# Two-layer block: feed-forward, attention, convolution and pooling mixer, second feed-forward

A Trainium2 kernel in raw Bass, and a series of changes to it. Each change is traced through the code, then its result is given.

Each of two layers runs a gated feed-forward, a mixer (prefill attention, paged cache attention, convolution, pooling) and a second feed-forward, with 156 weight units per layer. SP loads the units into six `raw` slots, ACT and DVE split each into `w_hi` and `w_lo` in three slots, and PE forms every product with a unit as three matmuls into PSUM. ACT copies and activates, DVE scales and subtracts, and Pool multiplies gate by up, loads cache pages and forms the pooling sums. One semaphore per event orders the engines: `says` raises it, and `wait` asks for the layer's base, an index and the start-up count held in `FIRST`. The `LA`, `LQ`, `gp`, `pp` and `osb` memsets each raise one such semaphore by one at the start.

## The inputs

The reference program's inputs, by name, type and shape:

~~~text
x_prompt: float32 [1, 256, 1024]
x_sample: float32 [8, 1, 1024]
cache_k: float32 [2, 80, 128, 2, 64]
cache_v: float32 [2, 80, 128, 2, 64]
cache_kidx: float32 [2, 80, 128, 64]
state_conv: float32 [2, 8, 30, 256]
state_pool: float32 [2, 8, 15, 256]
page_table: int32 [8, 8]
ffn1_norm_pre: float32 [2, 1024]
ffn1_w_gate: float32 [2, 1024, 2816]
ffn1_w_up: float32 [2, 1024, 2816]
ffn1_w_down: float32 [2, 2816, 1024]
ffn1_norm_post: float32 [2, 1024]
mix_norm_pre: float32 [2, 1024]
w_in: float32 [2, 1024, 1860]
conv_dw: float32 [2, 31, 256]
conv_dw_bias: float32 [2, 256]
conv_ln_gain: float32 [2, 256]
conv_ln_bias: float32 [2, 256]
conv_pw: float32 [2, 256, 256]
pool_w: float32 [2, 4, 64, 64]
pool_scale: float32 [2, 256]
w_out: float32 [2, 1024, 1024]
mix_norm_post: float32 [2, 1024]
ffn2_norm_pre: float32 [2, 1024]
ffn2_w_gate: float32 [2, 1024, 2816]
ffn2_w_up: float32 [2, 1024, 2816]
ffn2_w_down: float32 [2, 2816, 1024]
ffn2_norm_post: float32 [2, 1024]
~~~

## The kernel

This version passes the check below. Parts that the changes do not touch are left out, as marked.

~~~python
from contextlib import ExitStack
import numpy as np
import concourse.bass as bass
from concourse import mybir
F32, F32R, I32 = mybir.dt.float32, mybir.dt.float32r, mybir.dt.int32
AL = mybir.AluOpType
ACT = mybir.ActivationFunctionType
AX = mybir.AxisListType
D, DFF, DEPTH = 1024, 2816, 2
NP, NB = 256, 8
NT = NP + NB
KD, KF = D // 128, DFF // 128
HD, NH, IH = 64, 8, 4
PAGE, NPG = 128, 8
PAST = PAGE * NPG
TOPK_P, TOPK_S = 64, 256
CK, PB = 31, 15
EPS = 1e-6
SCALE = HD ** -0.5
U_FFN = 3 * KF
N_IN, N_OUT = 16, 8
U_MIX = U_FFN
U_FFN2 = U_MIX + N_IN + N_OUT
UNITS = U_FFN2 + U_FFN
RAW, SPLIT, KV = 6, 3, 4
TAIL = 2
PRE1, POST1, PREM, POSTM, PRE2, POST2, PRE1N = (8 * i for i in range(7))
DW = 56
DWB, LNG, LNB, PSC = DW + 2 * CK, DW + 2 * CK + 2, DW + 2 * CK + 4, DW + 2 * CK + 6
NPAR = PSC + 2
C_ID, C_PERM, C_DUP, C_DUPP, C_SWAP, C_ONE = (128 * i for i in range(6))
C_COS = 768
C_SIN = C_COS + NT
C_CNT = C_SIN + NT
C_CA0 = C_CNT + 2 * NT
C_CA1 = C_CA0 + 128
C_WIM = C_CA1 + 256
C_WXM = C_WIM + 32
NCONST = C_WXM + 64
DBG = 1
BIG = 1e30
TAKEN = -2e38
SIGNALS = dict(
    w_hi=UNITS, w_lo=UNITS, unit_done=UNITS,
    gs=2 * KF, silu=2 * KF, us=2 * KF, mid=2 * KF, h_hi=2 * KF, h_lo=2 * KF,
    y_done=14, y_out=24, sq_post=24, mm_post=24, rms_post=3, h_new=24,
# ... lines 47 to 52 left out
    o_shi=1, o_slo=1, dg=1,
    tanh=2, glu=2, conv=1, c_sum=1, c_cent=1, c_sq=1, c_var=1, c_rms=1, c_norm=1, c_silu=1,
    c_hi=1, c_lo=1, c_out=1, c_ohi=1, c_olo=1,
    pool_x=1, pool_y=1, pl_hi=1, pl_lo=1, pl_ohi=1, pl_olo=1,
    step=400, pstep=60, astep=40,
)
FIRST = dict(w_hi=2, w_lo=2, x_hi=8, x_lo=8, sq_pre=8, mm_pre=8, rms_pre=1, rstd=1,
             unit_done=1, gs=1, us=1, mid=1, h_lo=1)
def build(nc, xT, wts, par, cst, ptab, kT, vC, kxT, scT, spT,
          yT, okT, ovT, okiT, ocP, ocS, opP, opS):
    ctx = ExitStack()
    with ctx:
        at = [nc.sbuf_base + 64 - nc.sbuf_base % 64]
        def place(name, shape, dt, where=at):
            n = 4 * int(np.prod(shape[1:]))
            t = nc.alloc_sbuf_tensor_at(name, shape, dt, offset=where[0])
            where[0] += -(-n // 64) * 64
            assert where[0] <= nc.sbuf_usable_end, (name, where[0])
            return t
# ... lines 72 to 102 left out
        LA = place("LA", [128, NB, 64], F32)
        LQ = place("LQ", [128, 4, 32], F32)
# ... lines 105 to 114 left out
        X = place("X", [64, PAST + 1], F32, s1)
# ... lines 116 to 119 left out
        wk0 = place("wk0", [128, 128], F32, s2)
        vn = place("vn", [128, 2, 128], F32, s2)
        kiw = place("kiw", [128, NT], F32, s2)
        rd = place("rd", [32, PAST + 1], F32, s2)
        assert s2[0] <= s2_end
        bias_s = place("bias_s", [64, PAST + 1], F32)
        rtmp = place("rtmp", [128, 2, NT], F32)
        wi = place("wi", [128, 2, IH], F32)
        w4 = place("w4", [128, 32], F32)
        wx = place("wx", [32, 64], F32)
        kn = place("kn", [128, 4], F32)
        best = place("best", [128, 8], F32)
        best0 = place("best0", [128, 8], F32)
# ... lines 133 to 153 left out
        xp = place("xp", [128, 2, NT], F32, s_sq)
        pw = place("pw", [128, 2, NT], F32, s_sq)
        pa = place("pa", [128, PB + NP], F32)
        pb = place("pb", [128, PB + NP], F32)
        pl_hi = place("pl_hi", [128, 2, NT], F32R, s_sq)
        pl_lo = place("pl_lo", [128, 2, NT], F32R)
        if DBG: print("SBUF end", at[0], nc.sbuf_usable_end)
        assert s_kx[0] <= kx_end and s_gs[0] <= gs_end and s_sq[0] <= s_gs0
        PS = ctx.enter_context(nc.psum_tensor("PS", [128, 8, 512], F32))
        sem = {n: ctx.enter_context(nc.semaphore(n)) for n in SIGNALS}
        raw_full = [ctx.enter_context(nc.semaphore(f"raw_full{i}")) for i in range(RAW)]
        kv_full = [ctx.enter_context(nc.semaphore(f"kv_full{i}")) for i in range(KV)]
        setup, inputs, pars_full, kx_full, state_full, stored = (
            ctx.enter_context(nc.semaphore(n))
# ... lines 168 to 171 left out
        ones = con[:, C_ONE:C_ONE + 128]
        def says(name, ins, turns=1):
            made[name] = made.get(name, 0) + turns
            return ins.then_inc(sem[name], 1)
        def counted():
            for name, n in made.items():
                assert SIGNALS[name] == n, (name, n)
            made.clear()
        def wait(e, L, name, k):
            e.wait_ge(sem[name], L * SIGNALS[name] + (k + FIRST.get(name, 0)))
        ffn_loop = (KF - 1) // 3
        @block.sync
        def _(sp):
            for n in range(RAW):
                sp.dma_start(raw[:, n, :], wts[n]).then_inc(raw_full[n], 16)
            total = DEPTH * UNITS + TAIL
            turns = (total - RAW) // RAW
            with sp.Fori(0, turns) as i:
                for j in range(RAW):
                    sp.wait_ge(sem["w_hi"], i * RAW + (j + 1))
                    sp.wait_ge(sem["w_lo"], i * RAW + (j + 1))
                    sp.dma_start(raw[:, j, :], wts[bass.ds(i * RAW + (RAW + j), 1)].rearrange(
                        "a p n -> p (a n)")).then_inc(raw_full[j], 16)
            for n in range(RAW + turns * RAW, total):
                sp.wait_ge(sem["w_hi"], n - RAW + 1)
                sp.wait_ge(sem["w_lo"], n - RAW + 1)
                sp.dma_start(raw[:, n % RAW, :], wts[n]).then_inc(raw_full[n % RAW], 16)
        def raw_ready(e, L, u, i=0):
            e.wait_ge(raw_full[u % RAW], L * (16 * UNITS // RAW) + i * 16 + 16 * (u // RAW + 1))
        def split_free(e, L, u, i=0):
            wait(e, L, "unit_done", i * RAW + (u - SPLIT + 1))
        @block.scalar
        def _(act):
            def split(L, u, i=0, turns=1, first=False):
                raw_ready(act, L, u, i)
                if not first:
                    split_free(act, L, u, i)
                says("w_hi", act.activation(w_hi[:, u % SPLIT, :], raw[:, u % RAW, :], ACT.Copy), turns)
            def pre(L, k0, gain):
                for d in range(KD):
                    wait(act, L, "h_new", k0 + d + 1)
                    says("x_hi", act.activation(x_hi[:, d, :], h[:, d, :], ACT.Copy,
                                                scale=pars[:, gain + d:gain + d + 1]))
                    if d >= 4:
                        wait(act, L, "mm_pre", k0 + d - 3)
                    says("sq_pre", act.activation(sq_pre[:, d % 4, :], h[:, d, :], ACT.Square))
                wait(act, L, "mm_pre", k0 + KD)
                says("rms_pre", act.activation(rstd[:, :], PS[:, 7, 0:NT], ACT.Sqrt,
                                               scale=1.0 / D, bias=epsb[:, :]))
            def post(L, n, nxt):
                for d in range(KD):
                    if n == 1:
                        wait(act, L, "unit_done", U_MIX + N_IN + d + 1)
                    elif d < KD - 1:
                        wait(act, L, "y_done", 7 * (n // 2) + d + 1)
                    else:
                        wait(act, L, "unit_done", U_FFN if n == 0 else UNITS)
                    says("y_out", act.activation(y[:, d, :], PS[:, d, 0:NT], ACT.Copy))
                wait(act, L, "mm_post", 8 * n + 8)
                says("rms_post", act.activation(rstd_post[:, :], PS[:, 0, 0:NT], ACT.Sqrt,
                                                scale=1.0 / D, bias=epsb[:, :]))
                pre(L, 8 * n, nxt)
            def ffn(L, u0, f0):
                def silu(f, i=0, turns=1):
                    wait(act, L, "gs", i * 3 + (f0 + f + 1))
                    says("silu", act.activation(gs[:, f % 3, :], gs[:, f % 3, :], ACT.Silu), turns)
                def hi(f, k, i=0, turns=1):
                    wait(act, L, "mid", i * 3 + (f0 + f + 1))
                    out = h_hi[:, k, :] if isinstance(k, int) else h_hi[:, bass.ds(k, 1), :]
                    says("h_hi", act.activation(out, us[:, f % 3, :], ACT.Copy), turns)
                split(L, u0 + 2)
                silu(0)
                split(L, u0 + 3)
                with act.Fori(0, ffn_loop) as i:
                    for f in range(1, 4):
                        split(L, u0 + 2 * f + 2, i, ffn_loop)
                        silu(f, i, ffn_loop)
                        split(L, u0 + 2 * f + 3, i, ffn_loop)
                        hi(f - 1, i * 3 + (f - 1), i, ffn_loop)
                split(L, u0 + 46)
                hi(KF - 1, KF - 1)
                split(L, u0 + 47)
                with act.Fori(0, 3) as i:
                    for k in range(48, 54):
                        split(L, u0 + k, i, 3)
                split(L, u0 + 66)
                split(L, u0 + 67)
            def mixer(L):
                u0 = U_MIX
                def rope_ready():
                    pass
# ... lines 263 to 276 left out
                says("idx_dr", act.activation(rd[:, PAST:], PS[0:32, 6, 0:1], ACT.Relu, scale=SCALE))
                for m in range(9, 13):
                    split(L, u0 + m)
                for c in range(2):
                    wait(act, L, "chunk", 11 + 2 * c)
                    says("tanh", act.activation(cg[:, c, :], cg[:, c, :], ACT.Tanh, scale=0.5))
                    if c == 0:
                        split(L, u0 + 13)
                        split(L, u0 + 14)
                for m in range(15, 18):
                    split(L, u0 + m)
                def exps(j):
                    wait(act, L, "s_masked", j + 1)
                    for a in range(2):
                        for b, (lo, hi) in enumerate(((0, 256), (256, 384))):
                            t = sp_[:, j % 2, a, lo:hi]
                            ins = act.activation(t, t, ACT.Exp, scale=SCALE,
                                                 bias=spm[:, j % 2, 2 * a + b:2 * a + b + 1],
                                                 accum_out=sps[:, j % 2, 2 * a + b:2 * a + b + 1])
                    says("p_exp", ins)
# ... lines 297 to 312 left out
                says("p_stc", act.activation(pTs[:, :, :], PS[:, 7, :].rearrange(
                    "p (a b) -> p a b", a=NPG), ACT.Copy))
                wait(act, L, "v_used", NB)
                for q in range(4):
                    ins = act.activation(osb[32 * q:32 * q + 8, :, :], PS[32 * q:32 * q + 8, 2:4, 0:128], ACT.Copy)
# ... lines 318 to 329 left out
                wait(act, L, "c_silu", 1)
                says("c_hi", act.activation(cp_hi[:, :, :], cacc[:, :, :], ACT.Copy))
                wait(act, L, "pool_y", 1)
                says("pl_hi", act.activation(pl_hi[:, :, :], pw[:, :, :], ACT.Copy))
                wait(act, L, "c_out", 1)
                says("c_ohi", act.activation(h_hi[:, 0:2, :], PS[:, 4:6, 0:NT], ACT.Copy))
                wait(act, L, "unit_done", u0 + N_IN)
                for c in range(2):
                    ins = act.activation(h_hi[:, 2 + c, :], PS[:, 6 + c, 0:NT], ACT.Copy,
                                         scale=pars[:, PSC + c:PSC + c + 1])
                says("pl_ohi", ins)
                for m in range(18, 26):
                    split(L, u0 + m)
            act.wait_ge(inputs, 16 * 4)
            act.wait_ge(setup, 1)
            for u in range(2):
                act.wait_ge(raw_full[u], 16)
                act.activation(w_hi[:, u, :], raw[:, u, :], ACT.Copy).then_inc(sem["w_hi"], 1)
            for d in range(KD):
                act.activation(x_hi[:, d, :], h[:, d, :], ACT.Copy,
                               scale=pars[:, PRE1 + d:PRE1 + d + 1]).then_inc(sem["x_hi"], 1)
                if d >= 4:
                    act.wait_ge(sem["mm_pre"], d - 3)
                act.activation(sq_pre[:, d % 4, :], h[:, d, :], ACT.Square).then_inc(sem["sq_pre"], 1)
            act.wait_ge(sem["mm_pre"], KD)
            act.activation(rstd[:, :], PS[:, 7, 0:NT], ACT.Sqrt, scale=1.0 / D,
                           bias=epsb[:, :]).then_inc(sem["rms_pre"], 1)
            with act.Fori(0, DEPTH) as L:
                ffn(L, 0, 0)
# ... lines 359 to 365 left out
        def _(dve):
            tt, ts, stt = dve.tensor_tensor, dve.tensor_scalar, dve.scalar_tensor_tensor
            def split(L, u, i=0, turns=1):
                raw_ready(dve, L, u, i)
                split_free(dve, L, u, i)
                dve.wait_ge(sem["w_hi"], L * UNITS + i * RAW + (u + 1))
                says("w_lo", tt(w_lo[:, u % SPLIT, :], raw[:, u % RAW, :],
                                w_hi[:, u % SPLIT, :].bitcast(F32), AL.subtract), turns)
            def pre_lo(L, k, d, gain):
                wait(dve, L, "x_hi", k + d + 1)
                says("x_lo", stt(x_lo[:, d, :], h[:, d, :], pars[:, gain + d:gain + d + 1],
                                 x_hi[:, d, :].bitcast(F32), AL.mult, AL.subtract))
            def step(L, ins):
                says("step", ins)
                return made["step"]
            def after(L, k):
                wait(dve, L, "step", k)
            def post(L, n, gain, half, nxt):
                for d in range(KD):
                    wait(dve, L, "y_out", 8 * n + d + 1)
                    if d >= 4:
                        wait(dve, L, "mm_post", 8 * n + d - 3)
                    says("sq_post", tt(sq_post[:, d % 4, :], y[:, d, :], y[:, d, :], AL.mult))
                wait(dve, L, "rms_post", n + 1)
                after(L, step(L, dve.reciprocal(rstd_post[:, :], rstd_post[:, :])))
                scaled = []
                for d in range(KD + 2):
                    if d < KD:
                        scaled.append(step(L, stt(y[:, d, :], y[:, d, :], pars[:, gain + d:gain + d + 1],
                                                  rstd_post[:, :], AL.mult, AL.mult)))
                    if 0 < d <= KD:
                        after(L, scaled[d - 1])
                        says("h_new", stt(h[:, d - 1, :], y[:, d - 1, :], half, h[:, d - 1, :],
                                          AL.mult, AL.add))
                    if d > 1:
                        pre_lo(L, 8 * n, d - 2, nxt)
                wait(dve, L, "rms_pre", n + 1)
                says("rstd", dve.reciprocal(rstd[:, :], rstd[:, :]))
            def ffn(L, n, u0, f0):
                def gate(f, i=0, turns=1):
                    wait(dve, L, "unit_done", i * RAW + (u0 + 2 * f + 1))
                    if not isinstance(i, int):
                        wait(dve, L, "mid", i * 3 + (f0 + f - 2)) if f0 + f - 2 >= 0 and f > 2 else \
                            wait(dve, L, "mid", i * 3 + (f0 + max(f - 2, 0)))
                    says("gs", tt(gs[:, f % 3, :], PS[:, 2 * (f % 3), 0:NT], rstd[:, :], AL.mult), turns)
                def up(f, i=0, turns=1):
                    wait(dve, L, "unit_done", i * RAW + (u0 + 2 * f + 2))
                    wait(dve, L, "h_lo", i * 3 + (f0 + max(f - 2, 0)))
                    says("us", tt(us[:, f % 3, :], PS[:, 2 * (f % 3) + 1, 0:NT], rstd[:, :], AL.mult), turns)
                def lo(f, k, i=0, turns=1):
                    wait(dve, L, "h_hi", i * 3 + (f0 + f + 1))
                    if isinstance(k, int):
                        out, hi = h_lo[:, k, :], h_hi[:, k, :]
                    else:
                        out, hi = h_lo[:, bass.ds(k, 1), :], h_hi[:, bass.ds(k, 1), :]
                    says("h_lo", tt(out, us[:, f % 3, :], hi.bitcast(F32), AL.subtract), turns)
                split(L, u0 + 2)
                wait(dve, L, "rstd", n)
                gate(0)
                split(L, u0 + 3)
                up(0)
                with dve.Fori(0, ffn_loop) as i:
                    for f in range(1, 4):
                        split(L, u0 + 2 * f + 2, i, ffn_loop)
                        gate(f, i, ffn_loop)
                        split(L, u0 + 2 * f + 3, i, ffn_loop)
                        lo(f - 1, i * 3 + (f - 1), i, ffn_loop)
                        up(f, i, ffn_loop)
                split(L, u0 + 46)
                lo(KF - 1, KF - 1)
                split(L, u0 + 47)
                with dve.Fori(0, 3) as i:
                    for k in range(48, 54):
                        split(L, u0 + k, i, 3)
                split(L, u0 + 66)
                split(L, u0 + 67)
            def mixer(L):
                u0 = U_MIX
                perms, ropes = [0], [0]
                def chunk(m, *outs):
                    wait(dve, L, "unit_done", u0 + m + 1)
                    for n, (out, src, by) in enumerate(outs):
                        ins = stt(out, src, by[0], by[1], AL.mult, AL.mult)
                    says("chunk", ins)
                def plain(m, out):
                    chunk(m, (out, PS[:, m % 2, 0:NT], (1.0, rstd[:, :])))
                def rope(x, bank, own=None):
                    perms[0] += 1
                    wait(dve, L, "perm", perms[0])
                    tmp = rtmp[:, ropes[0] % 2, :]
                    if ropes[0] >= 2:
                        wait(dve, L, "rope", ropes[0] - 1)
                    tt(tmp, PS[:, bank, 0:NT], con[:, C_SIN:C_SIN + NT], AL.mult)
                    b = step(L, tt(x, x if own is None else own, con[:, C_COS:C_COS + NT], AL.mult))
                    after(L, b)
                    ropes[0] += 1
                    says("rope", tt(x, x, tmp, AL.add))
                split(L, u0 + 2)
                wait(dve, L, "rstd", 1)
                plain(0, qi[:, 0, :])
                split(L, u0 + 3)
                plain(1, qi[:, 1, :])
                split(L, u0 + 4)
# ... lines 469 to 518 left out
                rope(aq[:, 2, :], 2)
                split(L, u0 + 11)
                half_ = 0.5
                plain_cv = lambda m, c: chunk(m, (cv[:, c, :], PS[:, m % 2, 0:NT], (half_, rstd[:, :])))
                plain_cv(9, 0)
                rope(aq[:, 3, :], 3)
                wait(dve, L, "rope", 8)
                flat = LA[:, :, :].rearrange("p a b -> p (a b)")
                for j in range(4):
                    ins = dve.tensor_copy(flat[0:64, j * NB:j * NB + 456:65], aq[0:64, j, NP:])
                    ins = dve.tensor_copy(flat[64:128, (4 + j) * NB:(4 + j) * NB + 456:65], aq[64:128, j, NP:])
                says("la", ins)
                split(L, u0 + 12)
# ... lines 532 to 534 left out
                def glu(c):
                    wait(dve, L, "tanh", c + 1)
                    if c == 0:
                        dve.wait_ge(state_full, L * 32 + 32)
                    stt(gp[:, c, CK - 1:], cg[:, c, 0:NP], 1.0, cv[:, c, 0:NP], AL.add, AL.mult)
                    says("glu", stt(stc[:, c, :, CK - 1], cg[:, c, NP:], 1.0, cv[:, c, NP:], AL.add, AL.mult))
                glu(0)
                split(L, u0 + 14)
                plain(12, cg[:, 1, :])
                split(L, u0 + 15)
                glu(1)
                for c in range(2):
                    wait(dve, L, "unit_done", u0 + 13 + c + 1)
                    p = PS[:, (13 + c) % 2, 0:NT]
                    tt(pp[:, c, PB:], p[:, 0:NP], rstd[:, 0:NP], AL.mult)
                    tt(stp[:, c, :, PB], p[:, NP:], rstd[:, NP:], AL.mult)
                    says("chunk", tt(xp[:, c, :], p, rstd[:, :], AL.mult))
                    split(L, u0 + 16 + c)
                wait(dve, L, "chunk", 15)
# ... lines 554 to 586 left out
                def norm(j):
                    wait(dve, L, "p_exp", j + 1)
                    after(L, step(L, dve.reciprocal(sps[:, j % 2, :], sps[:, j % 2, :])))
                    for a in range(2):
                        for b, (lo, hi) in enumerate(((0, 256), (256, 384))):
                            t = sp_[:, j % 2, a, lo:hi]
                            ins = ts(t, t, sps[:, j % 2, 2 * a + b:2 * a + b + 1], None, AL.mult)
                    says("p_norm", ins)
# ... lines 595 to 667 left out
                for c in range(2):
                    ins = stt(h_lo[:, 2 + c, :], PS[:, 6 + c, 0:NT], pars[:, PSC + c:PSC + c + 1],
                              h_hi[:, 2 + c, :].bitcast(F32), AL.mult, AL.subtract)
                says("pl_olo", ins)
                for m in range(18, 26):
                    split(L, u0 + m)
            for t, name in ((LA, "unit_done"), (LQ, "gs"), (gp, "us"), (pp, "mid"), (osb, "h_lo")):
                flat = t[:].rearrange("p a b -> p (a b)")
                dve.memset(flat, 0.0).then_inc(sem[name], 1)
            dve.memset(epsb[:, :], EPS).then_inc(setup, 1)
            dve.wait_ge(inputs, 16 * 4)
            for u in range(2):
                dve.wait_ge(raw_full[u], 16)
                dve.wait_ge(sem["w_hi"], u + 1)
                tt(w_lo[:, u, :], raw[:, u, :], w_hi[:, u, :].bitcast(F32), AL.subtract).then_inc(sem["w_lo"], 1)
            for d in range(KD):
                dve.wait_ge(sem["x_hi"], d + 1)
                stt(x_lo[:, d, :], h[:, d, :], pars[:, PRE1 + d:PRE1 + d + 1],
                    x_hi[:, d, :].bitcast(F32), AL.mult, AL.subtract).then_inc(sem["x_lo"], 1)
            dve.wait_ge(sem["rms_pre"], 1)
            dve.reciprocal(rstd[:, :], rstd[:, :]).then_inc(sem["rstd"], 1)
            with dve.Fori(0, DEPTH) as L:
                ffn(L, 0, 0, 0)
# ... lines 691 to 700 left out
        def _(pe):
            def three(out, w, cols, hi, lo, start, stop):
                pe.matmul(out, w_hi[:, w, cols], hi, start=start, stop=False)
                pe.matmul(out, w_hi[:, w, cols], lo, start=False, stop=False)
                return pe.matmul(out, w_lo[:, w, cols], hi, start=False, stop=stop)
            def split_ready(L, u, i=0):
                pe.wait_ge(sem["w_lo"], L * UNITS + i * RAW + (u + 1))
            def col(k):
                return slice(128 * k, 128 * k + 128)
            def rows_by_k(out, u, xh, xl, each=None):
                for k in range(KD):
                    if each is not None:
                        each(k)
                    ins = three(out, u % SPLIT, col(k), xh[:, k, :], xl[:, k, :], k == 0, k == KD - 1)
                return ins
            def sums(L, n, sq, name, done, bank, each=None):
                for d in range(KD):
                    wait(pe, L, name, 8 * n + d + 1)
                    says(done, pe.matmul(PS[:, bank, 0:NT], ones, sq[:, d % 4, :],
                                         start=(d == 0), stop=(d == KD - 1)))
            def norms(L, n):
                sums(L, n, sq_post, "sq_post", "mm_post", 0)
                sums(L, n, sq_pre, "sq_pre", "mm_pre", 7)
            def ffn(L, n, u0, f0):
                def gate_up(f, i=0, turns=1, each=None):
                    for part in range(2):
                        u = u0 + 2 * f + part
                        split_ready(L, u, i)
                        if not isinstance(i, int):
                            wait(pe, L, ("gs", "us")[part], i * 3 + (f0 + max(f - 2, 0)))
                        ins = rows_by_k(PS[:, 2 * (f % 3) + part, 0:NT], u, x_hi, x_lo,
                                        each if part == 0 else None)
                        says("unit_done", ins, turns)
                def down(k, at_k, i=0, turns=1, order=range(KD), before={}, start=False, stop=False):
                    u = u0 + 2 * KF + k
                    split_ready(L, u, i)
                    wait(pe, L, "h_lo", i * 6 + (f0 + k + 1))
                    hi, lo = (t[:, at_k, :] if isinstance(at_k, int) else t[:, bass.ds(at_k, 1), :]
                              for t in (h_hi, h_lo))
                    for d in order:
                        if d in before:
                            wait(pe, L, "us", before[d])
                        ins = three(PS[:, d, 0:NT], u % SPLIT, col(d), hi, lo, start, stop)
                        if stop and d < KD - 1:
                            says("y_done", ins)
                    says("unit_done", ins, turns)
                gate_up(0, each=lambda k: wait(pe, L, "x_lo", 8 * (n - 1) + k + 1))
                with pe.Fori(0, ffn_loop) as i:
                    for f in range(1, 4):
                        gate_up(f, i, ffn_loop)
                down(0, 0, order=(6, 7, 2, 3, 4, 5, 0, 1), start=True,
                     before={2: f0 + 20, 4: f0 + 21, 0: f0 + 22})
                with pe.Fori(0, 3) as i:
                    for k in range(1, 7):
                        down(k, i * 6 + k, i, 3)
                for k in range(19, KF):
                    down(k, k, stop=(k == KF - 1))
            def mixer(L):
                u0 = U_MIX
                def unit(m, each=None):
                    split_ready(L, u0 + m)
                    if m >= 2:
                        wait(pe, L, "chunk", m - 1)
                    says("unit_done", rows_by_k(PS[:, m % 2, 0:NT], u0 + m, x_hi, x_lo, each))
                def perm(m, x, bank, which=C_PERM):
                    wait(pe, L, "chunk", m + 1)
                    return pe.matmul(PS[:, bank, 0:NT], con[:, which:which + 128], x, start=True, stop=True)
                unit(0, each=lambda k: wait(pe, L, "x_lo", k + 1))
                unit(1)
                unit(2)
# ... lines 771 to 779 left out
                says("perm", perm(3, ak[:, :], 7))
                wait(pe, L, "rope", 1)
                wait(pe, L, "wi_mask", 1)
                says("wi_x", pe.matmul(PS[0:32, 2, 0:64], w4[:, :], con[:, C_ONE:C_ONE + 64], start=True, stop=True))
                wait(pe, L, "rope", 2)
                for c in range(2):
                    ins = pe.matmul(PS[:, 3, NB * c:NB * c + NB], con[:, C_SWAP:C_SWAP + 128], qi[:, c, NP:],
                                    start=True, stop=True)
                says("swap", ins)
                unit(5)
                wait(pe, L, "rope", 3)
                wait(pe, L, "wi_w", 1)
                for hf in range(2):
# ... lines 793 to 796 left out
                    says("idx_p", ins)
                wait(pe, L, "rope", 4)
                for hf in range(2):
                    rows = slice(64 * hf, 64 * hf + 64)
# ... lines 801 to 809 left out
                says("perm", perm(5, aq[:, 0, :], 2))
                pe.wait_ge(kx_full, L * (16 * NB * NPG) + 16 * NB * NPG)
                for c in range(2):
                    wait(pe, L, "idx_relu", c + 1)
# ... lines 814 to 827 left out
                unit(8)
                wait(pe, L, "rope", 5)
                says("perm", perm(7, aq[:, 2, :], 2))
                unit(9)
# ... lines 832 to 835 left out
                def scores(j):
                    if j == 0:
                        wait(pe, L, "rope", 8)
                        wait(pe, L, "idx_x", 1)
                    if j >= 2:
# ... lines 841 to 875 left out
                for b in range(NB):
                    pe.wait_ge(kv_full[b % KV], L * 512 + 128 * (b // KV + 1))
                    for c in range(2):
                        ins = pe.matmul(PS[0:64, 4 + c, :], LA[:, b, :], kv[:, b % KV, 512 * c:512 * c + 512],
# ... lines 880 to 892 left out
                for b in range(NB):
                    pe.wait_ge(kv_full[b % KV], L * 512 + 256 + 128 * (b // KV + 1))
                    q = 32 * (b % 4)
                    for c in range(NPG):
# ... lines 897 to 927 left out
                wait(pe, L, "c_olo", 1)
                wait(pe, L, "pl_olo", 1)
                for o in range(KD):
                    split_ready(L, u0 + N_IN + o)
                    ins = rows_by_k(PS[:, o, 0:NT], u0 + N_IN + o, h_hi, h_lo)
                    says("unit_done", ins)
            pe.wait_ge(inputs, 16 * 4)
            for d in range(KD):
                pe.wait_ge(sem["sq_pre"], d + 1)
                pe.matmul(PS[:, 7, 0:NT], ones, sq_pre[:, d % 4, :], start=(d == 0),
                          stop=(d == KD - 1)).then_inc(sem["mm_pre"], 1)
            with pe.Fori(0, DEPTH) as L:
                ffn(L, 0, 0, 0)
# ... lines 941 to 947 left out
        def _(pool):
            def pstep(L, ins):
                says("pstep", ins)
                wait(pool, L, "pstep", made["pstep"])
            def ffn(L, f0):
                def mid(f, i=0, turns=1):
                    wait(pool, L, "silu", i * 3 + (f0 + f + 1))
                    wait(pool, L, "us", i * 3 + (f0 + f + 1))
                    says("mid", pool.tensor_tensor(us[:, f % 3, :], gs[:, f % 3, :], us[:, f % 3, :], AL.mult), turns)
                mid(0)
                with pool.Fori(0, ffn_loop) as i:
                    for f in range(1, 4):
                        mid(f, i, ffn_loop)
            def page(n):
                return pool.value_load(tab[0:1, bass.ds(n, 1)], min_val=0, max_val=kT.shape[1] - 1)
            def cache(L, b, src, free=None):
                with pool.Fori(0, NPG) as g:
                    if free is not None:
                        wait(pool, L, *free)
                    pg = page(g + b * NPG)
                    pool.dma_start(kv[:, b % KV, bass.ds(g * PAGE, PAGE)],
                                   src[bass.ds(L, 1), bass.ds(pg, 1)].rearrange("a b p n -> (a b p) n")) \
                        .then_inc(kv_full[b % KV], 16)
            pool.dma_start(h[:, :, :], xT).then_inc(inputs, 16)
            pool.dma_start(pars[:, :], par[0]).then_inc(inputs, 16)
            pool.dma_start(con[:, :], cst).then_inc(inputs, 16)
            pool.dma_start(tab[:, :], ptab).then_inc(inputs, 16)
            pool.wait_ge(inputs, 64)
            pool.wait_ge(setup, 1)
            with pool.Fori(0, DEPTH) as L:
                pool.dma_start(stc[:, :, :, 0:CK - 1], scT[bass.ds(L, 1)].rearrange("a p c b k -> p (a c) b k")) \
                    .then_inc(state_full, 16)
                pool.dma_start(stp[:, :, :, 0:PB], spT[bass.ds(L, 1)].rearrange("a p c b k -> p (a c) b k")) \
                    .then_inc(state_full, 16)
                for half in range(2):
                    with pool.Fori(0, 4) as m:
                        with pool.Fori(0, NPG) as g:
                            pg = page(m * (2 * NPG) + (g + half * NPG))
                            pool.dma_start(kx[64 * half:64 * half + 64, bass.ds(m, 1), bass.ds(g * PAGE, PAGE)]
                                           .rearrange("p a b -> p (a b)"),
                                           kxT[bass.ds(L, 1), bass.ds(pg, 1)].rearrange("a b p n -> (a b p) n")) \
                                .then_inc(kx_full, 16)
                for b in range(KV):
                    cache(L, b, kT)
                ffn(L, 0)
                out = lambda t: t[bass.ds(L, 1)].rearrange("a p n -> (a p) n")
                wait(pool, L, "rope", 4)
                pool.dma_start(out(okT), ak[:, :]).then_inc(stored, 16)
                pool.dma_start(out(ovT), av[:, :]).then_inc(stored, 16)
                pool.dma_start(out(okiT), ki[0:64, :]).then_inc(stored, 16)
                out4 = lambda t: t[bass.ds(L, 1)].rearrange("a p c b k -> p (a c) b k")
                wait(pool, L, "glu", 2)
                pool.dma_start(ocP[bass.ds(L, 1)].rearrange("a p c k -> p (a c) k"), gp[:, :, NP:]).then_inc(stored, 16)
                pool.dma_start(out4(ocS), stc[:, :, :, 1:]).then_inc(stored, 16)
                wait(pool, L, "pool_x", 1)
                pool.dma_start(opP[bass.ds(L, 1)].rearrange("a p c k -> p (a c) k"), pp[:, :, NP:]).then_inc(stored, 16)
                pool.dma_start(out4(opS), stp[:, :, :, 1:]).then_inc(stored, 16)
                add = lambda o, a, b: pool.tensor_tensor(o, a, b, AL.add)
                pstep(L, add(pa[:, 0:270], pp[:, 0, 0:270], pp[:, 0, 1:271]))
                add(pw[64:128, 0, 0:NP], pa[64:128, 12:12 + NP], pa[64:128, 14:14 + NP])
                pstep(L, pool.tensor_copy(pw[0:64, 0, 0:NP], pa[0:64, 14:14 + NP]))
                pstep(L, add(pa[:, 0:270], pp[:, 1, 0:270], pp[:, 1, 1:271]))
                pstep(L, add(pb[:, 0:268], pa[:, 0:268], pa[:, 2:270]))
                pstep(L, add(pa[:, 0:264], pb[:, 0:264], pb[:, 4:268]))
                add(pw[64:128, 1, 0:NP], pa[64:128, 0:NP], pa[64:128, 8:8 + NP])
                pstep(L, pool.tensor_copy(pw[0:64, 1, 0:NP], pa[0:64, 8:8 + NP]))
                pstep(L, pool.tensor_tensor(pw[:, :, :], pw[:, :, :],
                                            con[:, C_CNT:C_CNT + 2 * NT].rearrange("p (a b) -> p a b", a=2), AL.mult))
                says("pool_y", pool.tensor_tensor(pw[:, :, :], pw[:, :, :], xp[:, :, :], AL.subtract))
                for b in range(KV, NB):
                    cache(L, b, kT, ("k_used", b - KV + 1))
                for b in range(KV):
                    cache(L, b, vC, ("k_used", KV + b + 1))
                for b in range(KV, NB):
                    cache(L, b, vC, ("v_used", b - KV + 1))
                pool.wait_ge(stored, L * 112 + 112)
                ffn(L, KF)
                wait(pool, L, "x_lo", 24)
                pool.dma_start(pars[:, :], par[bass.ds(L + 1, 1)].rearrange("a p n -> (a p) n")).then_inc(pars_full, 16)
                pool.wait_ge(pars_full, L * 16 + 16)
                pool.sem_inc(sem["pstep"], SIGNALS["pstep"] - made["pstep"])
                made["pstep"] = SIGNALS["pstep"]
            counted()
            pool.dma_start(yT, h[:, :, :]).then_inc(stored, 16)
            pool.wait_ge(stored, DEPTH * 112 + 16)
def _units(w):
    k, n = w.shape[0] // 128, w.shape[1] // 128
    return w.reshape(k, 128, n, 128).transpose(2, 1, 0, 3).reshape(n, 128, k * 128)
# ... lines 1036 to 1068 left out
def kernel(**inputs):
# ... lines 1070 to 1122 left out
    args = [nc.dram_tensor("in_" + n, v.shape, mybir.dt.from_np(v.dtype), kind="ExternalInput").ap()
            for n, v in arrays.items()]
    args += [nc.dram_tensor("out_" + n, s, F32, kind="ExternalOutput").ap() for n, s in outs.items()]
# ... lines 1126 to 1140 left out
~~~

## The check

Each version is built for the chip and then run in the instruction-level simulator with its race detector on. The run must end, and the outputs must be finite and agree with the reference within bounds. A version can fail by a data race (a PSUM bank conflict among them), a semaphore race, a deadlock, NaN or inf, wrong values, a read of memory that it has not written, or a refusal by the build. The simulator fills memory that was never written with NaN and refuses most reads of bytes that still belong to an earlier tile.

## Change 1, to the kernel above

~~~diff
--- before.py
+++ after.py
@@ -37,7 +37,6 @@
 C_WIM = C_CA1 + 256
 C_WXM = C_WIM + 32
 NCONST = C_WXM + 64
-DBG = 1
 BIG = 1e30
 TAKEN = -2e38
 SIGNALS = dict(
@@ -56,8 +55,7 @@
     pool_x=1, pool_y=1, pl_hi=1, pl_lo=1, pl_ohi=1, pl_olo=1,
     step=400, pstep=60, astep=40,
 )
-FIRST = dict(w_hi=2, w_lo=2, x_hi=8, x_lo=8, sq_pre=8, mm_pre=8, rms_pre=1, rstd=1,
-             unit_done=1, gs=1, us=1, mid=1, h_lo=1)
+FIRST = dict(w_hi=2, w_lo=2, x_hi=8, x_lo=8, sq_pre=8, mm_pre=8, rms_pre=1, rstd=1)
 def build(nc, xT, wts, par, cst, ptab, kT, vC, kxT, scT, spT,
           yT, okT, ovT, okiT, ocP, ocS, opP, opS):
     ctx = ExitStack()
@@ -157,7 +155,6 @@
         pb = place("pb", [128, PB + NP], F32)
         pl_hi = place("pl_hi", [128, 2, NT], F32R, s_sq)
         pl_lo = place("pl_lo", [128, 2, NT], F32R)
-        if DBG: print("SBUF end", at[0], nc.sbuf_usable_end)
         assert s_kx[0] <= kx_end and s_gs[0] <= gs_end and s_sq[0] <= s_gs0
         PS = ctx.enter_context(nc.psum_tensor("PS", [128, 8, 512], F32))
         sem = {n: ctx.enter_context(nc.semaphore(n)) for n in SIGNALS}
@@ -199,7 +196,7 @@
         def raw_ready(e, L, u, i=0):
             e.wait_ge(raw_full[u % RAW], L * (16 * UNITS // RAW) + i * 16 + 16 * (u // RAW + 1))
         def split_free(e, L, u, i=0):
-            wait(e, L, "unit_done", i * RAW + (u - SPLIT + 1))
+            e.wait_ge(sem["unit_done"], L * UNITS + i * RAW + (u - SPLIT + 1))
         @block.scalar
         def _(act):
             def split(L, u, i=0, turns=1, first=False):
@@ -221,7 +218,7 @@
             def post(L, n, nxt):
                 for d in range(KD):
                     if n == 1:
-                        wait(act, L, "unit_done", U_MIX + N_IN + d + 1)
+                        act.wait_ge(sem["unit_done"], L * UNITS + (U_MIX + N_IN + d + 1))
                     elif d < KD - 1:
                         wait(act, L, "y_done", 7 * (n // 2) + d + 1)
                     else:
@@ -403,13 +400,13 @@
                 says("rstd", dve.reciprocal(rstd[:, :], rstd[:, :]))
             def ffn(L, n, u0, f0):
                 def gate(f, i=0, turns=1):
-                    wait(dve, L, "unit_done", i * RAW + (u0 + 2 * f + 1))
+                    dve.wait_ge(sem["unit_done"], L * UNITS + i * RAW + (u0 + 2 * f + 1))
                     if not isinstance(i, int):
                         wait(dve, L, "mid", i * 3 + (f0 + f - 2)) if f0 + f - 2 >= 0 and f > 2 else \
                             wait(dve, L, "mid", i * 3 + (f0 + max(f - 2, 0)))
                     says("gs", tt(gs[:, f % 3, :], PS[:, 2 * (f % 3), 0:NT], rstd[:, :], AL.mult), turns)
                 def up(f, i=0, turns=1):
-                    wait(dve, L, "unit_done", i * RAW + (u0 + 2 * f + 2))
+                    dve.wait_ge(sem["unit_done"], L * UNITS + i * RAW + (u0 + 2 * f + 2))
                     wait(dve, L, "h_lo", i * 3 + (f0 + max(f - 2, 0)))
                     says("us", tt(us[:, f % 3, :], PS[:, 2 * (f % 3) + 1, 0:NT], rstd[:, :], AL.mult), turns)
                 def lo(f, k, i=0, turns=1):
@@ -443,7 +440,7 @@
                 u0 = U_MIX
                 perms, ropes = [0], [0]
                 def chunk(m, *outs):
-                    wait(dve, L, "unit_done", u0 + m + 1)
+                    dve.wait_ge(sem["unit_done"], L * UNITS + (u0 + m + 1))
                     for n, (out, src, by) in enumerate(outs):
                         ins = stt(out, src, by[0], by[1], AL.mult, AL.mult)
                     says("chunk", ins)
@@ -544,7 +541,7 @@
                 split(L, u0 + 15)
                 glu(1)
                 for c in range(2):
-                    wait(dve, L, "unit_done", u0 + 13 + c + 1)
+                    dve.wait_ge(sem["unit_done"], L * UNITS + (u0 + 13 + c + 1))
                     p = PS[:, (13 + c) % 2, 0:NT]
                     tt(pp[:, c, PB:], p[:, 0:NP], rstd[:, 0:NP], AL.mult)
                     tt(stp[:, c, :, PB], p[:, NP:], rstd[:, NP:], AL.mult)
@@ -671,9 +668,9 @@
                 says("pl_olo", ins)
                 for m in range(18, 26):
                     split(L, u0 + m)
-            for t, name in ((LA, "unit_done"), (LQ, "gs"), (gp, "us"), (pp, "mid"), (osb, "h_lo")):
+            for t in (LA, LQ, gp, pp, osb):
                 flat = t[:].rearrange("p a b -> p (a b)")
-                dve.memset(flat, 0.0).then_inc(sem[name], 1)
+                dve.memset(flat, 0.0)
             dve.memset(epsb[:, :], EPS).then_inc(setup, 1)
             dve.wait_ge(inputs, 16 * 4)
             for u in range(2):
~~~

The change removes the debug print, drops `unit_done`, `gs`, `us`, `mid` and `h_lo` from `FIRST`, strips those increments from the start-up memsets, and writes several `unit_done` waits out by hand. Two things are to be checked: whether every wait on those five semaphores still names its producer's count, and whether the memsets of `LA`, `LQ`, `gp`, `pp` and `osb` stay ordered before later accesses.

`wait` forms `L * SIGNALS[name] + (k + FIRST.get(name, 0))`. After the diff neither `FIRST` nor a memset adds to the five semaphores. PE counts `unit_done` from 0, 156 per layer, so unit u of a layer ends at u + 1. In `post`, block d is unit 82 + d and the direct line asks for 83 + d. `split_free` asks for u - 2, the end of unit u - 3, which held the slot. `silu(0)` now asks `gs` for 1, the first one DVE raises. Each printed threshold falls by one exactly as its semaphore does.

The five memsets stand on DVE ahead of `dve.memset(epsb[:, :], EPS).then_inc(setup, 1)`, and the Trainium skill's PSUM page calls the VectorE queue strict FIFO. ACT and Pool pass `wait_ge(setup, 1)` before their first compute, so ACT's `osb` copies and Pool's reads of `gp` and `pp` follow. PE's first matmul waits for `sq_pre`, and DVE's first split for `w_hi`; ACT raises both after `setup`. That orders PE's reads, those of `LA` among them, and DVE's own later accesses.

Verdict: it passes the check.

Result: the version passed the check.

## Change 2, on top of change 1

~~~diff
--- before.py
+++ after.py
@@ -222,7 +222,7 @@
                     elif d < KD - 1:
                         wait(act, L, "y_done", 7 * (n // 2) + d + 1)
                     else:
-                        wait(act, L, "unit_done", U_FFN if n == 0 else UNITS)
+                        act.wait_ge(sem["unit_done"], L * UNITS + (U_FFN if n == 0 else UNITS))
                     says("y_out", act.activation(y[:, d, :], PS[:, d, 0:NT], ACT.Copy))
                 wait(act, L, "mm_post", 8 * n + 8)
                 says("rms_post", act.activation(rstd_post[:, :], PS[:, 0, 0:NT], ACT.Sqrt,
@@ -330,7 +330,7 @@
                 says("pl_hi", act.activation(pl_hi[:, :, :], pw[:, :, :], ACT.Copy))
                 wait(act, L, "c_out", 1)
                 says("c_ohi", act.activation(h_hi[:, 0:2, :], PS[:, 4:6, 0:NT], ACT.Copy))
-                wait(act, L, "unit_done", u0 + N_IN)
+                act.wait_ge(sem["unit_done"], L * UNITS + (u0 + N_IN))
                 for c in range(2):
                     ins = act.activation(h_hi[:, 2 + c, :], PS[:, 6 + c, 0:NT], ACT.Copy,
                                          scale=pars[:, PSC + c:PSC + c + 1])
@@ -1006,18 +1006,22 @@
                 pstep(L, add(pa[:, 0:270], pp[:, 1, 0:270], pp[:, 1, 1:271]))
                 pstep(L, add(pb[:, 0:268], pa[:, 0:268], pa[:, 2:270]))
                 pstep(L, add(pa[:, 0:264], pb[:, 0:264], pb[:, 4:268]))
-                add(pw[64:128, 1, 0:NP], pa[64:128, 0:NP], pa[64:128, 8:8 + NP])
-                pstep(L, pool.tensor_copy(pw[0:64, 1, 0:NP], pa[0:64, 8:8 + NP]))
+                pool.tensor_copy(pw[0:64, 1, 0:NP], pa[0:64, 8:8 + NP])
+                pstep(L, add(pw[64:128, 1, 0:NP], pa[64:128, 0:NP], pa[64:128, 8:8 + NP]))
                 pstep(L, pool.tensor_tensor(pw[:, :, :], pw[:, :, :],
                                             con[:, C_CNT:C_CNT + 2 * NT].rearrange("p (a b) -> p a b", a=2), AL.mult))
                 says("pool_y", pool.tensor_tensor(pw[:, :, :], pw[:, :, :], xp[:, :, :], AL.subtract))
                 for b in range(KV, NB):
-                    cache(L, b, kT, ("k_used", b - KV + 1))
+                    wait(pool, L, "k_used", b - KV + 1)
+                    cache(L, b, kT)
                 for b in range(KV):
-                    cache(L, b, vC, ("k_used", KV + b + 1))
+                    wait(pool, L, "k_used", KV + b + 1)
+                    cache(L, b, vC)
                 for b in range(KV, NB):
-                    cache(L, b, vC, ("v_used", b - KV + 1))
+                    wait(pool, L, "v_used", b - KV + 1)
+                    cache(L, b, vC)
                 pool.wait_ge(stored, L * 112 + 112)
+                wait(pool, L, "pl_olo", 1)
                 ffn(L, KF)
                 wait(pool, L, "x_lo", 24)
                 pool.dma_start(pars[:, :], par[bass.ds(L + 1, 1)].rearrange("a p n -> (a p) n")).then_inc(pars_full, 16)
~~~

The change writes two `unit_done` waits directly, swaps the last two `pw` half-writes on `pool`, hoists the `k_used` and `v_used` waits out of `cache`, and adds a `pl_olo` wait. Two things are to be checked: whether both `pw` halves have landed before the `C_CNT` multiply reads them, and whether `pl_olo` can arrive without work that `pool` issues after the new wait.

The copy into `pw[0:64, 1, 0:NP]` is queued first without a count, then the `add` into `pw[64:128, 1, 0:NP]` raises `pstep` and Pool waits for it. By the Trainium skill's GPSIMD page a Q7 core starts the next instruction only after its share of the last, and an instruction completes when all eight cores are done. Cores 0 to 3 own partitions 0 to 63, so they finish the copy before they answer for the `add`. Both halves have landed when the `C_CNT` multiply reads.

DVE raises `pl_olo` once per layer from `PS[:, 6 + c, 0:NT]` and ACT's `h_hi`. Pool's `pool_y` and cache loads are queued before the new wait; behind it stand `ffn(L, KF)` and the `pars` load. There `mid(0)` needs `silu` 23, made from gate units that PE runs after its own `wait(pe, L, "pl_olo", 1)`. Nothing behind the wait feeds `pl_olo`.

Each hoisted wait has one threshold for all 8 trips of `g`, so one wait covers them. `FIRST` has no `unit_done` here, so the direct counts 66, 82 and 156 equal the helper's.

Verdict: it passes the check.

Result: the version passed the check.

## Change 3, to the kernel above

~~~diff
--- before.py
+++ after.py
@@ -221,7 +221,7 @@
             def post(L, n, nxt):
                 for d in range(KD):
                     if n == 1:
-                        wait(act, L, "unit_done", U_MIX + N_IN + d + 1)
+                        act.wait_ge(sem["unit_done"], L * UNITS + (U_MIX + N_IN + d + 1))
                     elif d < KD - 1:
                         wait(act, L, "y_done", 7 * (n // 2) + d + 1)
                     else:
~~~

The change replaces the `wait` helper in ACT's `post`, for `n == 1`, with a direct `wait_ge` on `unit_done` at `L * UNITS + (U_MIX + N_IN + d + 1)`. Two things are to be checked: whether that count implies the matmuls into `PS[:, d, 0:NT]` are complete before the copy to `y`, and whether `norms` overwrites bank 0 only after `y_out` reports its copy.

`FIRST` keeps `unit_done=1` and the `LA` memset raises `unit_done` once, so after n PE units the count is n + 1. In layer 0 output block d is unit 82 + d and ends at 84 + d. The new line asks for 66 + 16 + d + 1 = 83 + d, the end of block d - 1.

ACT's mixer closes with `split(L, u0 + m)` up to m = 25, whose `split_free` asks for 66 + 25 - 3 + 1 + 1 = 90, the end of unit 88. That covers blocks 0 to 6. Block 7 is unit 89 and ends at 91, but its copy asks for 90, which is already met. So ACT reads `PS[:, 7, 0:NT]` for `y[:, 7, :]` while nothing stops PE from still accumulating its 24 matmuls into bank 7.

For bank 0, `sums` waits for `sq_post` at 8n + 1 before its first matmul, and DVE raises that after `y_out` 8n + 1, the copy of d = 0. That order holds. Bank 7 has none: ACT and PE collide in the same quadrants, and the copy takes an unfinished sum.

Verdict: it fails with a data race.

Result: the version failed with a data race.

~~~text
PsumBankConflict: PSUM bank conflict (core 0): Activation READ(PS) and the earlier PE WRITE(PS) both use PSUM bank 7, partitions 0-31, and nothing orders them: the earlier instruction is PE instruction #2371 and engine Activation is only synchronized with PE instructions through #2352. Two engines may not access one 2048-byte PSUM bank within the same 32-partition quadrant at the same time, reads included and whether or not their bytes overlap (here partitions 0-127 on PE and 0-127 on Activation): the bank is one single-ported RAM per partition and the hardware does not arbitrate. On trn2 the NEFF runs to completion and NRT reports TRAINIUM_NC_ERROR_TYPE_PSUM_COLLISION (NRT_EXEC_COMPLETED_WITH_ERR, code 1004), a colliding read can return corrupted data and a colliding Activation or DVE write is mostly dropped; measured for every pairing of a PE write, an Activation read or write and a DVE read or write in one block, clean across quadrants and across banks. Order the two with a semaphore wait, or put them on different banks. (neuron-cc's scheduler fences such pairs, in a pass concourse does not run; Tile serializes the accesses to each PSUM bank.)
[cut]
~~~

## Change 4, to the kernel above

~~~diff
--- before.py
+++ after.py
@@ -182,20 +182,62 @@
         ffn_loop = (KF - 1) // 3
         @block.sync
         def _(sp):
+            def unit(n, i=0):
+                if not isinstance(i, int) or n >= RAW:
+                    sp.wait_ge(sem["w_hi"], i * RAW + (n - RAW + 1))
+                    sp.wait_ge(sem["w_lo"], i * RAW + (n - RAW + 1))
+                src = wts[n] if isinstance(i, int) else \
+                    wts[bass.ds(i * RAW + n, 1)].rearrange("a p n -> p (a n)")
+                sp.dma_start(raw[:, n % RAW, :], src).then_inc(raw_full[n % RAW], 16)
+            def page(n):
+                return sp.value_load(tab[0:1, bass.ds(n, 1)], min_val=0, max_val=kT.shape[1] - 1)
+            def cache(src, L, b, g):
+                sp.dma_start(kv[:, b % KV, bass.ds(g * PAGE, PAGE)],
+                             src[L, bass.ds(page(g + b * NPG), 1)].rearrange("b p n -> (b p) n")) \
+                    .then_inc(kv_full[b % KV], 16)
+            def batch(src, L, b, free):
+                wait(sp, L, *free)
+                with sp.Fori(0, NPG) as g:
+                    cache(src, L, b, g)
             for n in range(RAW):
-                sp.dma_start(raw[:, n, :], wts[n]).then_inc(raw_full[n], 16)
-            total = DEPTH * UNITS + TAIL
-            turns = (total - RAW) // RAW
-            with sp.Fori(0, turns) as i:
-                for j in range(RAW):
-                    sp.wait_ge(sem["w_hi"], i * RAW + (j + 1))
-                    sp.wait_ge(sem["w_lo"], i * RAW + (j + 1))
-                    sp.dma_start(raw[:, j, :], wts[bass.ds(i * RAW + (RAW + j), 1)].rearrange(
-                        "a p n -> p (a n)")).then_inc(raw_full[j], 16)
-            for n in range(RAW + turns * RAW, total):
-                sp.wait_ge(sem["w_hi"], n - RAW + 1)
-                sp.wait_ge(sem["w_lo"], n - RAW + 1)
-                sp.dma_start(raw[:, n % RAW, :], wts[n]).then_inc(raw_full[n % RAW], 16)
+                unit(n)
+            sp.wait_ge(inputs, 64)
+            for L in range(DEPTH):
+                n = L * UNITS + RAW
+                with sp.Fori(0, NPG) as g:
+                    for j in range(RAW):
+                        unit(n + j, g)
+                    for b in range(NB):
+                        half = slice(64 * (b % 2), 64 * (b % 2) + 64)
+                        sp.dma_start(kx[half, b // 2, bass.ds(g * PAGE, PAGE)],
+                                     kxT[L, bass.ds(page(g + b * NPG), 1)].rearrange("b p n -> (b p) n")) \
+                            .then_inc(kx_full, 16)
+                n += NPG * RAW
+                with sp.Fori(0, NPG // 2) as i:
+                    for j in range(RAW):
+                        unit(n + j, i)
+                    for b in range(KV):
+                        for g in range(2):
+                            cache(kT, L, b, i * 2 + g)
+                n += NPG // 2 * RAW
+                end = L * UNITS + U_MIX + 21
+                for n in range(n, end):
+                    unit(n)
+                for b in range(KV, NB):
+                    batch(kT, L, b, ("k_used", b - KV + 1))
+                for b in range(KV):
+                    batch(vC, L, b, ("k_used", KV + b + 1))
+                for n in range(end, L * UNITS + U_FFN2):
+                    unit(n)
+                for b in range(KV, NB):
+                    batch(vC, L, b, ("v_used", b - KV + 1))
+                n = L * UNITS + U_FFN2
+                last = (L + 1) * UNITS + (RAW if L + 1 < DEPTH else TAIL)
+                with sp.Fori(0, (last - n) // RAW) as i:
+                    for j in range(RAW):
+                        unit(n + j, i)
+                for n in range(last - (last - n) % RAW, last):
+                    unit(n)
         def raw_ready(e, L, u, i=0):
             e.wait_ge(raw_full[u % RAW], L * (16 * UNITS // RAW) + i * 16 + 16 * (u // RAW + 1))
         def split_free(e, L, u, i=0):
@@ -958,16 +1000,6 @@
                 with pool.Fori(0, ffn_loop) as i:
                     for f in range(1, 4):
                         mid(f, i, ffn_loop)
-            def page(n):
-                return pool.value_load(tab[0:1, bass.ds(n, 1)], min_val=0, max_val=kT.shape[1] - 1)
-            def cache(L, b, src, free=None):
-                with pool.Fori(0, NPG) as g:
-                    if free is not None:
-                        wait(pool, L, *free)
-                    pg = page(g + b * NPG)
-                    pool.dma_start(kv[:, b % KV, bass.ds(g * PAGE, PAGE)],
-                                   src[bass.ds(L, 1), bass.ds(pg, 1)].rearrange("a b p n -> (a b p) n")) \
-                        .then_inc(kv_full[b % KV], 16)
             pool.dma_start(h[:, :, :], xT).then_inc(inputs, 16)
             pool.dma_start(pars[:, :], par[0]).then_inc(inputs, 16)
             pool.dma_start(con[:, :], cst).then_inc(inputs, 16)
@@ -979,16 +1011,6 @@
                     .then_inc(state_full, 16)
                 pool.dma_start(stp[:, :, :, 0:PB], spT[bass.ds(L, 1)].rearrange("a p c b k -> p (a c) b k")) \
                     .then_inc(state_full, 16)
-                for half in range(2):
-                    with pool.Fori(0, 4) as m:
-                        with pool.Fori(0, NPG) as g:
-                            pg = page(m * (2 * NPG) + (g + half * NPG))
-                            pool.dma_start(kx[64 * half:64 * half + 64, bass.ds(m, 1), bass.ds(g * PAGE, PAGE)]
-                                           .rearrange("p a b -> p (a b)"),
-                                           kxT[bass.ds(L, 1), bass.ds(pg, 1)].rearrange("a b p n -> (a b p) n")) \
-                                .then_inc(kx_full, 16)
-                for b in range(KV):
-                    cache(L, b, kT)
                 ffn(L, 0)
                 out = lambda t: t[bass.ds(L, 1)].rearrange("a p n -> (a p) n")
                 wait(pool, L, "rope", 4)
@@ -1014,12 +1036,6 @@
                 pstep(L, pool.tensor_tensor(pw[:, :, :], pw[:, :, :],
                                             con[:, C_CNT:C_CNT + 2 * NT].rearrange("p (a b) -> p a b", a=2), AL.mult))
                 says("pool_y", pool.tensor_tensor(pw[:, :, :], pw[:, :, :], xp[:, :, :], AL.subtract))
-                for b in range(KV, NB):
-                    cache(L, b, kT, ("k_used", b - KV + 1))
-                for b in range(KV):
-                    cache(L, b, vC, ("k_used", KV + b + 1))
-                for b in range(KV, NB):
-                    cache(L, b, vC, ("v_used", b - KV + 1))
                 pool.wait_ge(stored, L * 112 + 112)
                 ffn(L, KF)
                 wait(pool, L, "x_lo", 24)
~~~

The change moves the `kx` and `kv` page loads from the `pool` queue to the `sync` queue, interleaved with the weight loads. Two things are to be checked: whether the `kx` and `kv` bytes are free of earlier accesses when each load is issued, and whether every `k_used` and `v_used` wait on `sp` can be met using only weight units already issued.

Weight n waits for `w_hi` and `w_lo` at n - 5. In layer 1 the first `kx` load follows weight 167, so `w_lo` stands at 162 and DVE has split unit 161; its `split_free` needed PE unit 158. PE has thus passed all 156 units of layer 0 and its reads of `kx` and `kv`. ACT, DVE and Pool had to leave layer 0's mixer for that, so a buffer laid over `kx` through `s_kx` is done with as well. Within a layer a `kv` slot is refilled behind `k_used` b - 3, then `k_used` 5 + b, then `v_used` b - 3, each the count of the slot's last reader. Eight loads give the 128 that PE awaits in `kv_full`, and 64 give `kx_full` its 1024. The bytes are free at each load.

At the first `k_used` wait SP has issued weights through `u0 + 20`. PE's two `kv` loops stand ahead of mixer unit 15 and of its output units, so of the mixer's units PE itself needs only 0 to 14 before them. ACT and DVE split through `u0 + 17` before attention and 18 to 25 after. Pages for `k_used` 1 to 4 went out with weights 54 to 77, and each later batch is queued before the count it feeds. Weights `u0 + 21` to `u0 + 23` need only splits through `u0 + 17`. No wait depends on work behind it.

Verdict: it passes the check.

Result: the version passed the check.

## Change 5, to the kernel above

~~~diff
--- before.py
+++ after.py
@@ -409,7 +409,7 @@
                             wait(dve, L, "mid", i * 3 + (f0 + max(f - 2, 0)))
                     says("gs", tt(gs[:, f % 3, :], PS[:, 2 * (f % 3), 0:NT], rstd[:, :], AL.mult), turns)
                 def up(f, i=0, turns=1):
-                    wait(dve, L, "unit_done", i * RAW + (u0 + 2 * f + 2))
+                    dve.wait_ge(sem["unit_done"], L * UNITS + i * RAW + (u0 + 2 * f + 2))
                     wait(dve, L, "h_lo", i * 3 + (f0 + max(f - 2, 0)))
                     says("us", tt(us[:, f % 3, :], PS[:, 2 * (f % 3) + 1, 0:NT], rstd[:, :], AL.mult), turns)
                 def lo(f, k, i=0, turns=1):
~~~

The change replaces the `wait` helper in DVE's `up` with a direct `wait_ge` on `unit_done` at `L * UNITS + i * RAW + (u0 + 2 * f + 2)`. Two things are to be checked: whether that count, with the `LA` memset's increment included, implies the up unit's matmuls into `PS[:, 2 * (f % 3) + 1, 0:NT]` are complete, and whether `gate_up` waits on `us` before reusing that bank.

`FIRST` holds `unit_done=1` because the `LA` memset raises `unit_done` once, so after n PE units the count is n + 1. In layer 0 the gate unit of f = 0 is unit 0 and ends at 2; the up unit is unit 1 and ends at 3. The new line in `up(0)` asks for 0 + 0 + 2 = 2, the end of the gate unit.

DVE's earlier waits reach no further. `gate(0)` asks for 1 + 1 = 2, `split(L, u0 + 3)` asks for 1 + 1 = 2, and the `h_lo` wait asks for 1, which the `osb` memset gives. DVE therefore reads `PS[:, 1, 0:NT]` for `us` while PE runs the 24 matmuls of unit 1 into bank 1, with nothing between them.

In `gate_up` the up part waits for `us` through the helper. At i = 0 and f = 3 bank 1 comes round again, and the wait asks `us` for 1 + 1 = 2, the `gp` memset's count and that of `up(0)`, so `up(0)` has reported. PE's reuse is guarded, but that orders only the later write. The first read collides with PE in bank 1 and takes an unfinished sum.

Verdict: it fails with a data race.

Result: the version failed with a data race.

~~~text
PsumBankConflict: PSUM bank conflict (core 0): DVE READ(PS) and the earlier PE WRITE(PS) both use PSUM bank 1, partitions 0-31, and nothing orders them: the earlier instruction is PE instruction #56 and engine DVE is only synchronized with PE instructions through #32. Two engines may not access one 2048-byte PSUM bank within the same 32-partition quadrant at the same time, reads included and whether or not their bytes overlap (here partitions 0-127 on PE and 0-127 on DVE): the bank is one single-ported RAM per partition and the hardware does not arbitrate. On trn2 the NEFF runs to completion and NRT reports TRAINIUM_NC_ERROR_TYPE_PSUM_COLLISION (NRT_EXEC_COMPLETED_WITH_ERR, code 1004), a colliding read can return corrupted data and a colliding Activation or DVE write is mostly dropped; measured for every pairing of a PE write, an Activation read or write and a DVE read or write in one block, clean across quadrants and across banks. Order the two with a semaphore wait, or put them on different banks. (neuron-cc's scheduler fences such pairs, in a pass concourse does not run; Tile serializes the accesses to each PSUM bank.)
[cut]
~~~
